# A change to a kernel

A Trainium2 kernel in raw Bass. Each change is traced through the code before it is run; then its result is given, and at the end why.

## The inputs

From the reference program:

~~~python
D_MODEL = 1024
BATCH = 1
SEQ = 512
DEPTH = 2
DEC_BATCH = 1
DEC_SEQ = 512
PAST_LEN = 128
GRID_W = 64
EPS = 1e-6
MLA_HEADS = 8
QK_NOPE = 64
QK_ROPE = 32
V_DIM = 64
Q_LORA = 256
KV_LORA = 256
ROPE_THETA = 10000.0
ATTN_BLOCK = 128
MLA_WIDTH = MLA_HEADS * V_DIM
NA_HEADS = 8
NA_DIM = 64
NA_WIN_H = 8
NA_WIN_W = 16
NA_WIDTH = NA_HEADS * NA_DIM
MIX0_WIDTH = MLA_WIDTH + NA_WIDTH
IN0_SIZES = (Q_LORA, KV_LORA, QK_ROPE, NA_WIDTH, NA_WIDTH, NA_WIDTH, MIX0_WIDTH)
IN0_WIDTH = sum(IN0_SIZES)
ML_HEADS = 4
ML_INNER = 2 * D_MODEL
ML_DIM = ML_INNER // ML_HEADS
ML_CONV = 5
QKV_BLOCK = 4
QKV_NB = ML_INNER // QKV_BLOCK
ML_CHUNK = 128
N_EVEN = (DEPTH + 1) // 2
N_ODD = DEPTH // 2
kernel_name = 'hybrid_mla_natten_mlstm_encoder'
~~~

The reference program's inputs, by name, type and shape:

~~~text
x_prompt: float32 [1, 512, 1024]
x_sample: float32 [1, 512, 1024]
c_prompt: float32 [1, 1024]
c_sample: float32 [1, 1024]
g_norm: float32 [2, 1024]
w_ada: float32 [2, 1024, 3072]
b_ada: float32 [2, 3072]
g_final: float32 [1024]
w_in0: float32 [1, 1024, 3104]
g_qlat: float32 [1, 256]
g_kvlat: float32 [1, 256]
w_uq: float32 [1, 256, 768]
w_ukv: float32 [1, 256, 1024]
na_rpb: float32 [1, 8, 15, 31]
w_out0: float32 [1, 1024, 1024]
w_in1: float32 [1, 1024, 4096]
conv_w: float32 [1, 5, 2048]
conv_b: float32 [1, 2048]
w_q: float32 [1, 512, 4, 4]
w_k: float32 [1, 512, 4, 4]
w_v: float32 [1, 512, 4, 4]
w_gate: float32 [1, 6144, 16]
b_gate: float32 [1, 16]
g_mh: float32 [1, 2048]
skip: float32 [1, 2048]
w_out1: float32 [1, 2048, 1024]
~~~

## The kernel

This version passes the check below. Parts that the changes do not touch are left out, as marked.

~~~python
import concourse.bass as bass
from concourse import mybir
F32 = mybir.dt.float32
F32R = mybir.dt.float32r
ALU = mybir.AluOpType
ACT = mybir.ActivationFunctionType
AX = mybir.AxisListType
P = 128
D = 1024
T = 512
G = 2
DC = D // P
TM = T // P
EPS = 1e-6
LAT = 256
HEADS = 8
# ... lines 17 to 19 left out
GRID_W = 64
ROWS = T // GRID_W
WIN_W = 16
INNER = 2048
IC = INNER // P
ML_H = 4
HC = IC // ML_H
ML_D = INNER // ML_H
TAPS = 5
NEG = -1e30
RPB_R, RPB_C = 15, 31
PADW = 128
BANDS = 14
VA = dict(c=(0, 16), gn=(16, 32), bada=(32, 80), gfin=(80, 88), gq=(88, 90), gkv=(90, 92), convb=(92, 108))
VB = dict(convw=(0, 80), gmh=(80, 96), skip=(96, 112))
# ... lines 35 to 41 stand in the diff
B_LAT, B_NAQK, B_NAV, B_KR = 0, 4, 12, 16
B_GATE, B_OUT0 = 17, 25
# ... lines 44 to 47 left out
def trunk(nc, xs, vec_srcs, w_ada, w_in0, w_uq, w_ukv, rpb, w_out0, w_in1, w_q, w_k, w_v, w_gate, b_gate,
          w_out1, const_in, out):
    rpb_pad = nc.dram_tensor("rpb_pad", (HEADS * RPB_R, PADW), F32, kind="Internal").ap()
    sems = {}
    def sem(name):
        if name not in sems:
            sems[name] = nc.alloc_semaphore(name)
        return sems[name]
# ... lines 56 to 58 left out
    def take(n, at=None):
        lo = free[0] if at is None else at
        if at is None:
            free[0] += (n + 7) // 8 * 8
        assert lo + n <= 53200, (lo, n)
        return nc.alloc_sbuf_tensor_at(f"at_{lo}_{n}", [P, n], F32, offset=arena_at + 4 * lo)[:, :]
    def chunks(ap, w):
        return ap.rearrange("p (c w) -> p c w", w=w)
    def take_r(name, n, at=None):
        lo = free[0] if at is None else at
        if at is None:
            free[0] += n
        assert lo + n <= 53200, (name, lo, n)
        return nc.alloc_sbuf_tensor_at(name, [P, n], F32R, offset=arena_at + 4 * lo)[:, :]
    const = take(CONST_W)
    def cst(name, rows=P):
        a, b = CONST[name]
        return const[0:rows, a:b]
    ident = cst("ident")
    vecA, vecB = take(P), take(P)
    mod = take(2 * 24 * G).rearrange("p (l c g) -> p l c g", l=2, g=G)
    scl = take(2 * DC * G).rearrange("p (l c g) -> p l c g", l=2, g=G)
# ... lines 81 to 83 left out
    Gt = chunks(take(IC * P), P)
    BDv = chunks(take(IC * P), P)
    Weff = chunks(take(2 * IC * 40), 40)
# ... lines 87 to 92 stand in the diff
    acc = take(T)
    LAYER = free[0]
# ... lines 95 to 97 left out
    rowsA, rowsB = take(P), take(P)
    siluc = take(DC * G)
# ... lines 100 to 102 left out
    X = take(3 * IC * P).rearrange("p (w c m) -> p w c m", w=3, m=P)
    wg = chunks(take(3 * IC * 16), 16)
    ada_w = chunks(take(4 * 3 * D), 3 * D)
    modrow = take(3 * D)
# ... lines 107 to 111 left out
    Pt = chunks(take(3 * T, at=LAYER), T)
    PT = chunks(take(2 * T, at=LAYER + 3 * T), T)
    T2 = chunks(take(2 * 896, at=LAYER + 5 * T), 896)
    sb = chunks(take(2 * T, at=LAYER + 5 * T + 2 * 896), T)
    sq = chunks(take(4 * T), T)
    lnv = take(T)
# ... lines 118 to 141 left out
    def pair(name, hi_at, lo_at, n=DC):
        return (chunks(take_r(name + "_hi", n * T, at=hi_at), T), chunks(take_r(name + "_lo", n * T, at=lo_at), T))
# ... lines 144 to 148 left out
    xm = chunks(take(IC * T), T)
    xc = chunks(take(IC * T), T)
    L1 = free[0]
    sq1 = chunks(take(2 * T), T)
    lnv1 = take(T)
# ... lines 154 to 157 left out
    u_H = pair("u_h", LAYER, LAYER + IC * T, n=IC)
# ... lines 159 to 162 left out
    Pd = take(2 * 1280)
    Dm = chunks(take(4 * T), T)
# ... lines 165 to 171 stand in the diff
    bnst = take(4 * 6)
    mv = take(8).rearrange("p (m k) -> p m k", k=2)
    hrs = take(4)
    hln = take(4)
    free[0] = L1
    g_rows = [take(T, at=L1 + T * (8 + n)) for n in range(14)]
    yst = chunks(take(4 * D, at=LAYER), D)
    PS = [nc.alloc_psum_tensor(f"ps{n}", [P, T], F32) for n in range(8)]
    def ps(n):
        return PS[n][:, :]
    def va(name, n=0):
        return vecA[:, VA[name][0] + n:VA[name][0] + n + 1]
    def vb(name, n=0):
        return vecB[:, VB[name][0] + n:VB[name][0] + n + 1]
    ADA = 2 * DC
    with nc.Block() as block:
        @block.sync
        def _(sp):
            sp.dma_start(const, const_in[:, :]).then_inc(sem("p_const"), 16)
            for k, (tile, row, src) in enumerate(vec_srcs):
                t = rowsA if tile == 0 else rowsB
                n = src.shape[0]
                sp.wait_ge(sem("p_zero"), 2)
                sp.dma_start(t[row:row + n, :], src).then_inc(sem("p_rows"), 16)
# ... lines 196 to 203 left out
        def _(pool):
            for w, src in enumerate((w_q, w_k, w_v)):
                pool.dma_start(Araw[:, w], src.rearrange("(c n) o i -> (n o) c i", n=32)).then_inc(sem("p_raw"), 16)
            pool.dma_start(wg, w_gate.rearrange("(c p) n -> p c n", p=P)).then_inc(sem("p_wg"), 16)
# ... lines 208 to 214 left out
            lo = GRID_W - WIN_W
            pool.dma_start(rpbt[0:120, 0:RPB_C], rpb).then_inc(sem("p_rpb"), 16)
            pool.wait_ge(sem("p_rpb"), 16)
            pool.tensor_copy(padt[0:120, lo:lo + RPB_C], rpbt[0:120, 0:RPB_C][:, ::-1]).then_inc(sem("p_pad"), 1)
# ... lines 219 to 223 left out
        def _(dve):
            def mod_rows(dve, l):
                dve.wait_ge(sem("p_ada_used"), DC * (l + 1))
                if l:
# ... lines 228 to 233 stand in the diff
            dve.tensor_copy(vecA, ps(0)[:, 0:P]).then_inc(sem("p_vec"), 1)
            dve.tensor_copy(vecB, ps(0)[:, P:2 * P]).then_inc(sem("p_vec"), 1)
            dve.wait_ge(sem("p_raw"), 48)
            blk = cst("blk").unsqueeze(2).to_broadcast([P, 32, 4])
            for w in range(3):
                for c in range(IC):
                    a = Araw[:, w, c, :].unsqueeze(1).to_broadcast([P, 32, 4])
                    dve.tensor_tensor(X[:, w, c, :].rearrange("p (n i) -> p n i", i=4), a, blk, ALU.mult)\
# ... lines 242 to 247 stand in the diff
                dve.tensor_copy(Gt[:, c], ps(c % 2)[:, 0:P]).then_inc(sem("p_folded"), 1)
                dve.tensor_copy(BDv[:, c], ps(c % 2)[:, P:2 * P]).then_inc(sem("p_folded"), 1)
                for k in range(2):
                    dve.tensor_copy(Weff[:, 2 * c:2 * c + 2, 32 * k:32 * k + 8].rearrange("p a (d j) -> p a d j", d=2),
# ... lines 252 to 263 stand in the diff
                    dve.scalar_tensor_tensor(scl[:, l, :, g], mod[:, l, DC:2 * DC, g], 1.0,
                                             vecA[:, lo + 8 * l:lo + 8 * l + 8], ALU.add, ALU.mult)\
                        .then_inc(sem("p_mod"), 1)
        @block.scalar
        def _(act):
            act.wait_ge(sem("p_vec"), 1)
            act.activation(siluc.rearrange("p (k g) -> p g k", g=G),
# ... lines 271 to 277 stand in the diff
                for k in range(DC):
                    b = DC * l + k
                    pe.wait_ge(sem(f"p_w{b % 4}"), 16 * (b // 4 + 1))
                    for n in range(6):
                        lo = 32 * (n % 4)
# ... lines 283 to 303 stand in the diff
                pe.matmul(b[:, 0:P], X[:, 1, c], X[:, 0, c], start=True, stop=True)
                pe.transpose(b[:, P:2 * P], X[:, 2, c], ident)
                pe.matmul(b[:, 2 * P:2 * P + 16], X[:, 0, c], wg[:, c], start=True, stop=False)
# ... lines 307 to 315 stand in the diff
        def cut(w, lo, n=P):
            return w[:, lo:lo + n].rearrange("(k p) n -> p k n", p=P)
# ... lines 318 to 332 left out
        return cut(w_out1[half * D:(half + 1) * D, :], j * P)
# ... lines 334 to 355 left out
        pe.matmul(o, stationary[0], moving[0], start=first, stop=False)
        pe.matmul(o, stationary[0], moving[1], start=False, stop=False)
        return pe.matmul(o, stationary[1], moving[0], start=False, stop=final)
    def pool_squares(pool, n, sqb):
        for c in range(DC):
# ... lines 361 to 363 left out
            else:
                pool.wait_ge(sem("sq_added"), DC * (n - 1) + c)
                pool.tensor_tensor(acc, acc, sqb[:, c % 2], ALU.add).then_inc(sem("sq_added"), 1)
# ... lines 367 to 377 stand in the diff
                if c >= 2:
                    dve.wait_ge(sem("h_lo"), DC * n + c - 1)
                dve.scalar_tensor_tensor(htmp[:, c % 2], xT[:, c], sclg[:, l, c:c + 1], rstd, ALU.mult, ALU.mult)\
                    .then_inc(sem("h_scaled"), 1)
            if c >= 1:
                k = c - 1
                dve.wait_ge(sem("h_hi"), DC * n + k + 1)
                dve.scalar_tensor_tensor(h[1][:, k], htmp[:, k % 2], modg[:, l, k:k + 1], h[0][:, k].bitcast(F32),
                                         ALU.add, ALU.subtract).then_inc(sem("h_lo"), 1)
    def act_h(act, n, l, h):
        for c in range(DC):
            act.wait_ge(sem("h_scaled"), DC * n + c + 1)
            act.activation(h[0][:, c], htmp[:, c % 2], ACT.Identity, bias=modg[:, l, c:c + 1]).then_inc(sem("h_hi"), 1)
    def pe_project(pe, b, out_ap, src, h_use=None):
        pe.wait_ge(sem("w_lo"), b + 1)
        for k in range(DC):
            if h_use is not None:
                pe.wait_ge(sem("h_lo"), DC * h_use + k + 1)
            last = three(pe, out_ap, (whi[:, b % PAIRS, k], wlo[:, b % PAIRS, k]), (src[0][:, k], src[1][:, k]),
                         k == 0, k == DC - 1)
        last.then_inc(sem("blk_done"), 1)
    with nc.Fori(0, G) as g:
        with nc.Block() as block:
            @block.sync
            def _(sp):
                for k in range(2):
                    for dst, w, a, e in ((uq[:, k, 0:512], w_uq, 0, NOPE), (uq[:, k, 512:768], w_uq, NOPE, QK),
                                         (ukv[:, k, 0:512], w_ukv, 0, NOPE), (ukv[:, k, 512:1024], w_ukv, NOPE, NOPE + VD)):
                        src = w[k * P:(k + 1) * P, :].rearrange("p (h d) -> p h d", h=HEADS)[:, :, a:e]
                        sp.dma_start(dst.rearrange("p (h d) -> p h d", h=HEADS), src).then_inc(sem("up_in"), 16)
                stream_weights(sp, B_GATE)
            @block.tensor
            def _(pe):
                pe.wait_ge(sem("x_in"), 16 * TM)
# ... lines 412 to 419 left out
                    last = pe.matmul(ps(4), cst("ones"), sq[:, c % 4], start=(c == 0), stop=(c == DC - 1))
# ... lines 421 to 435 left out
                                last = pe.matmul(ps(5 + n), cst("ones"), lsq[:, 2 * n + c], start=(c == 0), stop=(c == 1))
# ... lines 437 to 443 left out
            def evacuate(copy, b):
                src = ps(b % 4)
# ... lines 446 to 451 left out
                if b < B_KR:
                    return copy(navT[:, (b - B_NAV) % 2], src, 1.0)
                return copy(kr[0:32, :], src[0:32], 1.0)
# ... lines 455 to 459 left out
            def dve_copy(o, i, s):
                return nc.vector.tensor_scalar(o, i, s, None, ALU.mult)
            def act_copy(o, i, s):
                return nc.scalar.activation(o, i, ACT.Copy, scale=s)
            @block.vector
            def _(dve):
                dve.tensor_copy(modg.rearrange("p l c -> p (l c)"),
                                mod[:, :, :, bass.ds(g, 1)].rearrange("p l c a -> p (l c a)")).then_inc(sem("modg"), 1)
# ... lines 468 to 471 left out
                    dve.tensor_copy(xT[:, c], ps(c % 4)).then_inc(sem("xT_copied"), 1)
                dve.wait_ge(sem("xT_copied"), DC)
# ... lines 474 to 480 stand in the diff
                        dve_split(dve, b + PAIRS)
                        continue
                    if b == B_NAV + 3:
                        for n, rs in enumerate((lrs[:, 0], lrs[:, 1])):
                            dve.wait_ge(sem("lat_rstd"), n + 1)
                            for c in range(2):
                                dve.scalar_tensor_tensor(lat[:, 2 * n + c], lat[:, 2 * n + c],
                                                         va("gkv" if n else "gq", c), rs, ALU.mult, ALU.mult)\
# ... lines 489 to 496 left out
            def _(act):
                for c in range(DC):
                    act.wait_ge(sem("xT_copied"), c + 1)
                    if c >= 4:
                        act.wait_ge(sem("sq_summed"), c - 3)
# ... lines 502 to 508 stand in the diff
                        act_split(act, b + PAIRS)
                        continue
# ... lines 511 to 514 left out
                    if b == B_NAV:
                        for n in range(2):
                            act.wait_ge(sem("lat_ms"), n + 1)
                            act.activation(lnl[:, n], ps(5 + n), ACT.Ln, bias=cst("eps"), scale=1.0 / LAT)\
                                .then_inc(sem("lat_ln"), 1)
                        for n in range(2):
                            act.wait_ge(sem("lat_ln"), n + 1)
                            act.activation(lrs[:, n], lnl[:, n], ACT.Exp, scale=-0.5).then_inc(sem("lat_rstd"), 1)
# ... lines 523 to 529 left out
        with nc.Block() as block:
# ... lines 531 to 533 left out
            def _(act):
                for n in range(2):
                    act.wait_ge(sem("b_full"), J_QPE + n + 1)
                    act.activation(qpe[:, n], b_bank(J_QPE + n), ACT.Copy, scale=QS).then_inc(sem("b_act"), 1)
# ... lines 538 to 546 left out
            def _(dve):
                dve.wait_ge(sem("b_full"), J_KR + 1)
                dve.tensor_tensor(t1[0:32, 2], b_bank(J_KR)[0:32], cst("sin", 32), ALU.mult).then_inc(sem("b_t1"), 1)
                dve.wait_ge(sem("b_t1"), 1)
                dve.wait_ge(sem("b_t0"), 1)
                dve.tensor_tensor(kcat[64:96, 0], t0[0:32, 2], t1[0:32, 2], ALU.add).then_inc(sem("b_kpe"), 1)
                for k in range(2):
                    dve.wait_ge(sem("b_full"), J_QR + k + 1)
                    dve.tensor_tensor(t1[:, k], b_bank(J_QR + k), cst("sin"), ALU.mult).then_inc(sem("b_t1"), 1)
                for h in range(HEADS):
                    k, lo = h // 4, 32 * (h % 4)
# ... lines 558 to 570 left out
            def _(pool):
                pool.tensor_tensor(t0[0:32, 2], kr[0:32, :], cst("cos", 32), ALU.mult).then_inc(sem("b_t0"), 1)
                for k in range(2):
                    pool.wait_ge(sem("b_act"), k + 1)
                    pool.tensor_tensor(t0[:, k], qpe[:, k], cst("cos"), ALU.mult).then_inc(sem("b_t0"), 1)
# ... lines 576 to 612 left out
        UN = 2 * HEADS * TM
        with nc.Block() as block:
            SB = (0, 1, 6, 7)
            LT, LV = 2, 4
            @block.sync
            def _(sp):
                for h in range(HEADS):
                    if h >= 2:
                        sp.wait_ge(sem("c_bias"), TM * (h - 1))
                    for rr in range(2):
                        src = bass.AP(tensor=rpb_pad.tensor, offset=h * RPB_R * PADW + (1 - rr) * PADW,
# ... lines 624 to 628 left out
            def _(pool):
                band = cst("band").unsqueeze(1).to_broadcast([P, BANDS, GRID_W])
                for h in range(HEADS):
                    pool.wait_ge(sem(f"t2_in{h % 2}"), 32 * (h // 2 + 1))
                    t = T2[:, h % 2].rearrange("p (e k) -> p e k", k=GRID_W)
                    pool.tensor_tensor(t, t, band, ALU.add).then_inc(sem("t2_ready"), 1)
# ... lines 635 to 670 left out
            def _(dve):
                for i in range(UN + LV):
                    if i < UN:
                        u, m = divmod(i, TM)
                        dve.wait_ge(sem("c_s"), i + 1)
                        src = ps(SB[i % 4])
                        if u >= HEADS:
# ... lines 678 to 684 left out
                            bias = T2[:, h % 2].rearrange("p (e k) -> p e k", k=GRID_W)[:, e:e + ROWS, ::-1]
# ... lines 686 to 688 left out
                            src = sb[:, i % 2]
                        dve.tensor_reduce(nmx[:, i:i + 1], src, AX.X, ALU.max, negate=True).then_inc(sem("c_max"), 1)
                    if i >= LV:
# ... lines 692 to 694 left out
                        dve.reciprocal(rinv[:, j:j + 1], rsum[:, j:j + 1]).then_inc(sem("c_ri"), 1)
                        dve.wait_ge(sem("c_ri"), j + 1)
                        dve.wait_ge(sem("c_pv"), j + 1)
                        dve.tensor_scalar(otok[:, m, u * VD:(u + 1) * VD], ps(4 + j % 2)[:, 0:VD], rinv[:, j:j + 1],
                                          None, ALU.mult).then_inc(sem("c_o"), 1)
            @block.scalar
            def _(act):
                for i in range(UN + LT):
                    if i < UN:
# ... lines 704 to 706 left out
                        src = ps(SB[i % 4]) if i < UN // 2 else sb[:, i % 2]
# ... lines 708 to 715 left out
        def residual(n, b0, kblocks, src, l, sqb, pe_ready):
# ... lines 717 to 730 left out
            def on_dve(dve):
                for j in range(DC):
# ... lines 733 to 735 left out
                    dve.scalar_tensor_tensor(xT[:, j], ps(4 + j % 4), modg[:, l, 16 + j:17 + j], xT[:, j],
                                             ALU.mult, ALU.add).then_inc(sem("x_upd"), 1)
# ... lines 738 to 746 left out
        with nc.Block() as block:
# ... lines 748 to 774 left out
            def _(dve):
                dve_h(dve, 1, 0, h_D)
                for c in range(DC):
# ... lines 778 to 780 left out
                    dve.tensor_tensor(otmp[:, c % 2], ps(c % 2), sg0[:, c % 2], ALU.mult).then_inc(sem("d_tmp"), 1)
# ... lines 782 to 787 left out
        def pe_up(pe):
            for c in range(IC):
                if c >= 3:
                    pe.wait_ge(sem("e_conv"), TAPS * (c - 2))
                pe_project(pe, B_XM + c, ps(E_BANK + c % 3), h_E, h_use=2 if c == 0 else None)
# ... lines 793 to 799 stand in the diff
                    act.wait_ge(sem("blk_done"), B_XM + c + 1)
                    act.activation(xm[:, c], ps(E_BANK + c % 3), ACT.Copy).then_inc(sem("e_xm"), 1)
                    act_split(act, B_XM + c + PAIRS)
                if c >= 1:
                    act.wait_ge(sem("e_conv"), TAPS * c)
# ... lines 805 to 811 stand in the diff
                dve.wait_ge(sem("e_xm"), c + 1)
                if c >= 2:
                    dve.wait_ge(sem("e_xc"), c - 1)
                dve.tensor_scalar(y, src, vb("convw", 2 * IC + c), None, ALU.mult).then_inc(sem("e_conv"), 1)
                for n, t in enumerate((0, 1, 3, 4)):
                    d = t - 2
                    lo, hi = max(0, -d), T - max(0, d)
                    dve.wait_ge(sem("e_conv"), TAPS * c + n + 1)
                    dve.scalar_tensor_tensor(y[:, lo:hi], src[:, lo + d:hi + d], vb("convw", t * IC + c),
                                             y[:, lo:hi], ALU.mult, ALU.add).then_inc(sem("e_conv"), 1)
                dve_split(dve, B_XM + c + PAIRS)
        (gI, gF, gE, gL, gLF, gOnes, gBf, gBr, gB, gA, gMf, gMr, gBM, gFl) = [r[0:8, :] for r in g_rows]
        def pe_gates(pe, c):
            pe.wait_ge(sem("e_xc"), c + 1)
            for a, src in ((0, xc), (1, xm)):
                last = pe.matmul(ps(GATE_BANK)[0:40], Weff[:, 2 * c + a], src[:, c],
                                 start=(c == 0 and a == 0), stop=(c == IC - 1 and a == 1))
            if c == IC - 1:
                last.then_inc(sem("f_pre"), 1)
        def pe_gate_columns(pe):
            pe.wait_ge(sem("f_fl"), 1)
            for m in range(TM):
                pe.transpose(ps(3)[:, 16 * m:16 * m + 8], gA[:, m * P:(m + 1) * P], ident[0:8, 0:8])
                last = pe.transpose(ps(3)[:, 16 * m + 8:16 * m + 16], gFl[:, m * P:(m + 1) * P], ident[0:8, 0:8])
            last.then_inc(sem("f_cols"), 1)
            pe.wait_ge(sem("f_colc"), 1)
        def act_gates(act):
            act.wait_ge(sem("f_abs"), 1)
            act.activation(gE, gE, ACT.Exp, scale=-1.0).then_inc(sem("f_act"), 1)
            act.wait_ge(sem("f_act"), 1)
            act.activation(gL, gE, ACT.Ln, bias=cst("one", 8)).then_inc(sem("f_act"), 1)
# ... lines 843 to 849 stand in the diff
                ins.then_inc(sem("f_dve"), 1)
                dve.wait_ge(sem("f_dve"), n[0])
            def blend(o, fwd, bwd):
                link(dve.tensor_scalar(o, fwd, cst("mf", 8), None, ALU.mult))
                link(dve.scalar_tensor_tensor(o, bwd, cst("mb", 8), o, ALU.mult, ALU.add))
            dve.memset(gOnes, 1.0)
            dve.wait_ge(sem("f_pre"), 1)
# ... lines 857 to 862 stand in the diff
            dve.tensor_tensor_scan(gBf, gOnes, gLF, 0.0, ALU.mult, ALU.add)
            link(dve.tensor_tensor_scan(gBr[:, ::-1], gOnes, gLF[:, ::-1], 0.0, ALU.mult, ALU.add))
            blend(gB, gBf, gBr)
            link(dve.tensor_tensor(gA, gI, gB, ALU.subtract))
            dve.tensor_tensor_scan(gMf, gOnes, gA, 0.0, ALU.mult, ALU.max)
            link(dve.tensor_tensor_scan(gMr[:, ::-1], gOnes, gA[:, ::-1], 0.0, ALU.mult, ALU.max))
            blend(mrow[0:8, :], gMf, gMr)
            dve.tensor_tensor(gBM, gB, mrow[0:8, :], ALU.add).then_inc(sem("f_bm"), 1)
            dve.wait_ge(sem("f_cols"), 1)
            dve.tensor_copy(cols.rearrange("p m k r -> p (m k r)"), ps(3)[:, 0:64]).then_inc(sem("f_colc"), 1)
        OFF = ((0, 512, 896, 1152), (0, 128, 384, 768))
        def span(d, j):
            return (j * P, T) if d == 0 else (0, (j + 1) * P)
        def Pw(d, j):
            lo, hi = span(d, j)
            return Pd[:, 1280 * d + OFF[d][j]:1280 * d + OFF[d][j] + hi - lo]
        with nc.Block() as block:
            @block.sync
            def _(sp):
# ... lines 882 to 896 stand in the diff
                            else:
                                pe.wait_ge(sem("g_kk"), n - 5)
                        if h > 0:
                            if n < 2:
                                if h >= 2:
                                    pe.wait_ge(sem("g_u"), HC * (h - 2) + 3 + n)
# ... lines 903 to 909 left out
                        if n < 4:
                            for c in range(HC):
                                last = pe.matmul(o[:, c * P:(c + 1) * P], xm[:, h * HC + c, n * P:(n + 1) * P],
                                                 BDv[:, h * HC + c], start=True, stop=True)
                            last.then_inc(sem("g_vf"), 1)
                        else:
                            c = h * HC + n - 4
                            pe.matmul(o, Gt[:, c], xc[:, c], start=True, stop=True).then_inc(sem("g_kf"), 1)
                def maxima(h):
                    for d in range(2):
                        if h > 0:
                            pe.wait_ge(sem("g_D"), 14 * h)
                            pe.wait_ge(sem("g_den"), h)
                        r = 4 * d + h
                        lo = CONST["sel"][0] + r * P
                        last = pe.matmul(ps(2 + d), const[0:8, lo:lo + P], mrow[0:8, :], start=True, stop=True)
                    last.then_inc(sem("g_mf"), 1)
                def scores(h):
                    for j in range(TM):
                        if j == 0:
                            pe.wait_ge(sem("g_kk"), 4 * h + 4)
                        if h == 0 and j == TM - 1:
# ... lines 932 to 934 left out
                        for c in range(HC):
                            last = pe.matmul(ps(4 + j), kk[:, c, j * P:(j + 1) * P], xc[:, h * HC + c],
                                             start=(c == 0), stop=(c == HC - 1))
                        last.then_inc(sem("g_s"), 1)
                def values(h):
                    pe.wait_ge(sem("g_P"), 8 * h + 8)
                    pe.wait_ge(sem("g_v"), 4 * h + 4)
                    def weighted(d, m, o, rhs):
                        js = range(0, m + 1) if d == 0 else range(m, TM)
                        for j in js:
# ... lines 945 to 960 stand in the diff
                        n = h * HC + c
                        if c < 2:
                            pe.wait_ge(sem("g_kk"), 4 * min(h + 2, ML_H) - 1 + c)
                        else:
                            pe.wait_ge(sem("g_u"), n - 1)
                        for m in range(TM):
                            last = pe.transpose(ps(c % 2)[:, m * P:(m + 1) * P], hs[:, m, c * P:(c + 1) * P], ident)
# ... lines 968 to 975 stand in the diff
                        pe_gate_columns(pe)
                        maxima(0)
                    values(h)
                    if h + 1 < ML_H:
# ... lines 980 to 983 left out
            def _(act):
# ... lines 985 to 994 left out
                for h in range(ML_H):
                    act.wait_ge(sem("g_mf"), h + 1)
                    act.wait_ge(sem("g_Mm"), 2 * h + 2)
                    for j in range(TM):
                        if j >= 2 or h > 0:
                            act.wait_ge(sem("g_P"), 8 * h + 2 * (j - 1))
                        for d in range(2):
                            lo, hi = span(d, j)
                            a = cols[:, j, 0, 4 * d + h:4 * d + h + 1]
                            sl = Dm[:, 2 * (j % 2) + d]
                            act.activation(sl[:, j * P:(j + 1) * P], Mm[:, d, j * P:(j + 1) * P], ACT.Exp, bias=a,
                                           scale=-1.0).then_inc(sem("g_D"), 1)
                            lo, hi = (lo + P, hi) if d == 0 else (lo, hi - P)
                            if hi > lo:
                                act.activation(sl[:, lo:hi], ps(2 + d)[:, lo:hi], ACT.Exp, bias=a, scale=-1.0)\
                                    .then_inc(sem("g_D"), 1)
                    act.wait_ge(sem("g_den"), h + 1)
                    for m in range(TM):
                        act.wait_ge(sem("g_num"), 4 * h + m + 1)
                        if m or h:
                            act.wait_ge(sem("g_hs"), 4 * h + m)
# ... lines 1016 to 1025 stand in the diff
                def link(ins):
                    dves[0] += 1
                    ins.then_inc(sem("g_dve"), 1)
                    dve.wait_ge(sem("g_dve"), dves[0])
                def copy_k(h):
                    if h == 0:
                        dve.wait_ge(sem("e_xc"), IC)
                    for c in range(HC):
                        dve.wait_ge(sem("g_kf"), 4 * h + c + 1)
                        dve.tensor_copy(kk[:, c], ps(c % 2)).then_inc(sem("g_kk"), 1)
                def maxima(h):
                    dve.wait_ge(sem("g_mf"), h + 1)
                    for d in range(2):
                        mask = cst("dmb" if d else "dmf").unsqueeze(1).to_broadcast([P, TM, P])
# ... lines 1040 to 1047 stand in the diff
                    for j in range(TM):
                        dve.wait_ge(sem("g_s"), 4 * h + j + 1)
                        nD += 3 if j in (0, TM - 1) else 4
                        dve.wait_ge(sem("g_D"), nD)
                        for d in range(2):
                            lo, hi = span(d, j)
# ... lines 1054 to 1059 stand in the diff
                    dd = den.rearrange("p (d m) -> p d m", d=2)
                    fl = cols[:, :, 1, :].rearrange("p m (d h) -> p d m h", d=2)[:, :, :, h]
                    src = ps(2)[:, 0:8].rearrange("p (d m) -> p d m", d=2)
                    link(dve.scalar_tensor_tensor(dd, src, -1.0, fl, ALU.mult, ALU.max))
                    link(dve.tensor_tensor(dd, src, dd, ALU.max))
                    dve.reciprocal(dd, dd).then_inc(sem("g_den"), 1)
                    dve.wait_ge(sem("g_den"), h + 1)
                    for m in range(TM):
                        dve.wait_ge(sem("g_nf"), 4 * h + m + 1)
                        if h > 0 and m == 0:
                            dve.wait_ge(sem("g_tr"), 4 * h)
                        dve.scalar_tensor_tensor(hs[:, m], ps(4 + 2 * (m % 2) + 1), den[:, 4 + m:5 + m], nf,
                                                 ALU.mult, ALU.add).then_inc(sem("g_hs"), 1)
# ... lines 1073 to 1092 stand in the diff
            @block.sync
            def _(sp):
                stream_weights(sp, B_END)
                sp.wait_ge(sem("blk_done"), B_OUT1)
                for m in range(TM):
                    sp.dma_start(xin[:, m], xs[G - 1, m * P:(m + 1) * P, :]).then_inc(sem("x_in"), 16)
# ... lines 1099 to 1102 left out
            def _(pe):
                for c in range(IC):
# ... lines 1105 to 1109 left out
            def _(act):
                act_h(act, 3, 1, h_E)
                for c in range(IC):
# ... lines 1113 to 1119 left out
            def _(dve):
                dve_h(dve, 3, 1, h_E)
                for c in range(IC):
# ... lines 1123 to 1125 left out
                    dve.tensor_tensor(utmp[:, c % 2], xm[:, c], sg1[:, c % 2], ALU.mult).then_inc(sem("h_tmp"), 1)
# ... lines 1127 to 1129 left out
                        .then_inc(sem("h_u"), 1)
                h_dve(dve)
# ... lines 1132 to 1144 stand in the diff
                for n in range(1, 8, 2):
                    dve.wait_ge(sem("i_full"), n + 1)
                    dve.tensor_copy(yst[:, n // 2, T:D], ps(1 + n % 4)).then_inc(sem("i_ev_dve"), 1)
            @block.tensor
            def _(pe):
                for n in range(8):
# ... lines 1151 to 1155 left out
                    for c in range(4):
                        last = pe.transpose(ps(1 + n % 4)[:, c * P:(c + 1) * P], xT[:, 4 * half + c, m * P:(m + 1) * P], ident)
                    last.then_inc(sem("i_full"), 1)
            @block.sync
            def _(sp):
                for m in range(TM):
# ... lines 1162 to 1165 left out
                sp.wait_ge(sem("y_out"), 16 * TM)
                sp.wait_ge(sem("x_in"), 16 * TM)
# ... lines 1168 to 1171 left out
def constants():
    import numpy as np
    c = np.zeros((P, CONST_W), np.float32)
    def put(name, v, rows=P):
        a, b = CONST[name]
        c[0:rows, a:b] = v
# ... lines 1178 to 1183 left out
    put("perm", perm)
    put("ones", 1.0)
    inv = (np.float32(1.0) / (np.float32(10000.0) ** (np.arange(0, ROPE, 2, dtype=np.float32) / np.float32(ROPE)))).astype(np.float32)
    ang = (np.arange(T, dtype=np.float32)[:, None] * inv[None, :]).astype(np.float32)
    put("cos", np.tile(np.cos(ang).T, (8, 1)))
    put("sin", np.tile(np.sin(ang).T, (8, 1)))
    s, t = np.arange(P)[:, None], np.arange(P)[None, :]
    put("dmf", np.where(t < s, -NEG, 0.0))
    put("dmb", np.where(t > s, -NEG, 0.0))
    sel = np.zeros((8, 8, P))
    for r in range(8):
        sel[r, r, :] = 1.0
    put("sel", sel.reshape(8, 8 * P), 8)
    col, key = np.arange(P)[:, None] % GRID_W, np.arange(GRID_W)[None, ::-1]
    lo = np.clip(col - WIN_W // 2, 0, GRID_W - WIN_W)
    put("band", np.where((key >= lo) & (key < lo + WIN_W), 0.0, NEG))
    put("blk", (np.arange(P)[:, None] // 4 == np.arange(32)[None, :]).astype(np.float32))
    put("mf", (np.arange(P)[:, None] < 4).astype(np.float32))
# ... lines 1202 to 1207 stand in the diff
    import concourse.bacc as bacc
    from concourse.bass_utils import run_bass_kernel_spmd
    a = {k: np.asarray(v) for k, v in inputs.items()}
    arrays = {
        "xs": np.stack([a["x_prompt"][0], a["x_sample"][0]]),
        "cp": a["c_prompt"].reshape(8, P), "cs": a["c_sample"].reshape(8, P),
        "gn": a["g_norm"].reshape(16, P), "bada": a["b_ada"].reshape(48, P), "gfin": a["g_final"].reshape(8, P),
        "gq": a["g_qlat"].reshape(2, P), "gkv": a["g_kvlat"].reshape(2, P), "convb": a["conv_b"].reshape(16, P),
        "convw": a["conv_w"].reshape(80, P), "gmh": a["g_mh"].reshape(16, P), "skip": a["skip"].reshape(16, P),
# ... lines 1217 to 1224 left out
    out = nc.dram_tensor("out", (G, T, D), F32, kind="ExternalOutput").ap()
    rows = [(0, 0, t["cp"]), (0, 8, t["cs"]), (0, VA["gn"][0], t["gn"]), (0, VA["bada"][0], t["bada"]),
            (0, VA["gfin"][0], t["gfin"]), (0, VA["gq"][0], t["gq"]), (0, VA["gkv"][0], t["gkv"]),
            (0, VA["convb"][0], t["convb"]), (1, VB["convw"][0], t["convw"]), (1, VB["gmh"][0], t["gmh"]),
            (1, VB["skip"][0], t["skip"])]
# ... lines 1230 to 1234 left out
~~~

## The check

Each version is built for the chip and then run in the instruction-level simulator with its race detector on. The run must end, and the outputs must be finite and agree with the reference within bounds. A version can fail by a data race, a semaphore race, a deadlock, NaN or inf, wrong values, a read of memory that it has not written, or a refusal by the build. The simulator fills memory that was never written with NaN and refuses most reads of bytes that still belong to an earlier tile. The race detector takes semaphore waits and drains, with what follows from them, as order. Queue order serves between TensorE's matmuls and transposes, except in the row-tile case below; on another engine it does not order a compute instruction's write after an earlier compute instruction's read, whatever the distance. It also counts as data races, when nothing orders them, two engines on one PSUM bank and 32-partition quadrant, reads included; two matmuls from different row tiles of one tiling mode into one bank and quadrant; and two Pool instructions in which different Q7 cores both read or both write the same 16 partitions, the cores being counted from each operand's start partition. A wait on an engine's compute instruction covers its earlier compute instructions. Most reads of SBUF or PSUM bytes last written under another tensor's name are refused, padding included.

## Change 1, to the kernel above

~~~diff
--- before.py
+++ after.py
@@ -35,7 +35,7 @@
 CONST = {}
 _at = 0
 for _n, _w in (("ident", P), ("perm", P), ("ones", P), ("cos", T), ("sin", T), ("dmf", P), ("dmb", P),
-               ("sel", 8 * P), ("band", GRID_W), ("blk", 32), ("mf", 1), ("mb", 1), ("eps", 1), ("one", 1)):
+               ("sel", 8 * P), ("band", GRID_W), ("blk", 32), ("mf", 1), ("mb", 1), ("eps", 1), ("one", 1), ("mhalf", 1)):
     CONST[_n] = (_at, _at + _w)
     _at += _w
 CONST_W = _at
@@ -87,6 +87,7 @@
     xT = chunks(take(DC * T), T)
     htmp = chunks(take(2 * T), T)
     rstd = take(T)
+    warm = take(1)
     whi = take_r("w_hi", PAIRS * DC * P).rearrange("p (s k n) -> p s k n", s=PAIRS, k=DC)
     wlo = take_r("w_lo", PAIRS * DC * P).rearrange("p (s k n) -> p s k n", s=PAIRS, k=DC)
     wring = take(SLOTS * DC * P).rearrange("p (s k n) -> p s k n", s=SLOTS, k=DC)
@@ -165,7 +166,7 @@
     Mm = chunks(take(2 * T), T)
     nf = take(T)
     hs = chunks(take(4 * T), T)
-    skx = take(T)
+    denr = take(T)
     mrow = take(T)
     cols = take(64).rearrange("p (m k r) -> p m k r", m=4, k=2)
     den = take(8)
@@ -228,6 +229,12 @@
                     dve.wait_ge(sem("p_modT"), 1)
                 for n in range(6):
                     dve.tensor_copy(modrow[0:G, n * T:(n + 1) * T], ps(2 + n)[32 * (n % 4):32 * (n % 4) + G]).then_inc(sem("p_modrow"), 1)
+            def mod_columns(dve, l):
+                dve.wait_ge(sem("p_modT"), l + 1)
+                lo = VA["bada"][0] + 24 * l
+                dve.tensor_tensor(mod[:, l], ps(l)[:, 0:48].rearrange("p (c g) -> p c g", g=G),
+                                  vecA[:, lo:lo + 24].unsqueeze(2).to_broadcast([P, 24, G]), ALU.add)\
+                    .then_inc(sem("p_mod"), 1)
             dve.memset(rowsA, 0.0).then_inc(sem("p_zero"), 1)
             dve.memset(rowsB, 0.0).then_inc(sem("p_zero"), 1)
             dve.wait_ge(sem("p_vecT"), 1)
@@ -242,6 +249,7 @@
                         .then_inc(sem("p_X"), 1)
             dve.memset(Weff.rearrange("p c x -> p (c x)"), 0.0).then_inc(sem("p_weff0"), 1)
             mod_rows(dve, 0)
+            mod_columns(dve, 0)
             dve.wait_ge(sem("p_weff0"), 1)
             for c in range(IC):
                 dve.wait_ge(sem("p_fold"), c + 1)
@@ -252,12 +260,8 @@
                                     ps(c % 2)[:, 2 * P:2 * P + 32].rearrange("p (a d k j) -> p a d k j", a=2, d=2, k=2)
                                     [:, :, :, k, :]).then_inc(sem("p_folded"), 1)
             mod_rows(dve, 1)
-            dve.wait_ge(sem("p_modT"), 2)
-            lo = VA["bada"][0]
-            bias = vecA[:, lo:lo + 48].unsqueeze(2).to_broadcast([P, 48, G])
-            dve.tensor_tensor(mod.rearrange("p l c g -> p (l c) g"),
-                              ps(1)[:, 0:96].rearrange("p (c g) -> p c g", g=G), bias, ALU.add).then_inc(sem("p_mod"), 1)
-            dve.wait_ge(sem("p_mod"), 1)
+            mod_columns(dve, 1)
+            dve.wait_ge(sem("p_mod"), 2)
             lo = VA["gn"][0]
             for l in range(2):
                 for g in range(G):
@@ -271,7 +275,7 @@
                            vecA[:, 0:16].rearrange("p (g k) -> p g k", g=G), ACT.Silu).then_inc(sem("p_silu"), 1)
         @block.tensor
         def _(pe):
-            def ada(l):
+            def ada(l, between=None):
                 pe.wait_ge(sem("p_silu"), 1)
                 if l:
                     pe.wait_ge(sem("p_modrow"), 6)
@@ -283,21 +287,14 @@
                         last = pe.matmul(ps(2 + n)[lo:lo + G], siluc[:, G * k:G * k + G], ada_w[:, b % 4, n * T:(n + 1) * T],
                                          start=(k == 0), stop=(k == DC - 1))
                     last.then_inc(sem("p_ada_used"), 1)
-            def ada_T(l):
-                pe.wait_ge(sem("p_modrow"), 6 * (l + 1))
-                for c in range(3 * DC):
-                    at = G * (3 * DC * l + c)
-                    last = pe.transpose(ps(1)[:, at:at + G], modrow[0:G, c * P:(c + 1) * P], ident[0:G, 0:G])
-                last.then_inc(sem("p_modT"), 1)
-            pe.wait_ge(sem("p_const"), 16)
-            pe.wait_ge(sem("p_rows"), 16 * len(vec_srcs))
-            pe.transpose(ps(0)[:, 0:P], rowsA, ident)
-            pe.transpose(ps(0)[:, P:2 * P], rowsB, ident).then_inc(sem("p_vecT"), 1)
-            ada(0)
-            pe.wait_ge(sem("p_vec"), 2)
-            pe.wait_ge(sem("p_wg"), 16)
-            pe.wait_ge(sem("p_X"), 48)
-            for c in range(IC):
+                    if between:
+                        for c in range(IC // DC * k, IC // DC * (k + 1)):
+                            between(c)
+            def fold(c):
+                if c == 0:
+                    pe.wait_ge(sem("p_mod"), 1)
+                    pe.wait_ge(sem("p_wg"), 16)
+                    pe.wait_ge(sem("p_X"), 48)
                 if c >= 2:
                     pe.wait_ge(sem("p_folded"), 4 * (c - 1))
                 b = ps(c % 2)
@@ -307,9 +304,20 @@
                 pe.matmul(b[:, 2 * P:2 * P + 16], X[:, 1, c], wg[:, IC + c], start=False, stop=True)
                 pe.matmul(b[:, 2 * P + 16:2 * P + 32], X[:, 2, c], wg[:, 2 * IC + c], start=True, stop=True)\
                     .then_inc(sem("p_fold"), 1)
+            def ada_T(l):
+                pe.wait_ge(sem("p_modrow"), 6 * (l + 1))
+                for c in range(3 * DC):
+                    at = G * c
+                    last = pe.transpose(ps(l)[:, at:at + G], modrow[0:G, c * P:(c + 1) * P], ident[0:G, 0:G])
+                last.then_inc(sem("p_modT"), 1)
+            pe.wait_ge(sem("p_const"), 16)
+            pe.wait_ge(sem("p_rows"), 16 * len(vec_srcs))
+            pe.transpose(ps(0)[:, 0:P], rowsA, ident)
+            pe.transpose(ps(0)[:, P:2 * P], rowsB, ident).then_inc(sem("p_vecT"), 1)
+            ada(0)
+            ada_T(0)
+            ada(1, fold)
             pe.wait_ge(sem("p_folded"), 4 * IC)
-            ada_T(0)
-            ada(1)
             ada_T(1)
     prologue_sems = set(sems) | {"x_in"}
     def w_src(b):
@@ -367,11 +375,14 @@
     def pe_mean_square(pe, n, bank):
         pe.wait_ge(sem("sq_added"), DC * n)
         pe.matmul(ps(bank), cst("ones"), acc, start=True, stop=True).then_inc(sem("ms_full"), 1)
-    def act_rstd(act, n, bank, ln_t):
+    def act_root(act, n, bank, root):
+        act.activation(warm, cst("one"), ACT.Sqrt).then_inc(sem("warm"), 1)
         act.wait_ge(sem("ms_full"), n + 1)
-        act.activation(ln_t, ps(bank), ACT.Ln, bias=cst("eps"), scale=1.0 / D).then_inc(sem("ln_done"), 1)
-        act.wait_ge(sem("ln_done"), n + 1)
-        act.activation(rstd, ln_t, ACT.Exp, scale=-0.5).then_inc(sem("rstd_done"), 1)
+        act.activation(root, ps(bank), ACT.Sqrt, bias=cst("eps"), scale=1.0 / D).then_inc(sem("root_done"), 1)
+    def dve_rstd(dve, n, root):
+        dve.wait_ge(sem("root_done"), n + 1)
+        dve.reciprocal(rstd, root).then_inc(sem("rstd_done"), 1)
+        dve.wait_ge(sem("rstd_done"), n + 1)
     def dve_h(dve, n, l, h):
         for c in range(DC + 1):
             if c < DC:
@@ -474,7 +485,7 @@
                 dve.wait_ge(sem("modg"), 2)
                 for b in range(PAIRS):
                     dve_split(dve, b)
-                dve.wait_ge(sem("rstd_done"), 1)
+                dve_rstd(dve, 0, lnv)
                 dve_h(dve, 0, 0, h_A)
                 for b in range(B_GATE):
                     if b % 2 == 0:
@@ -502,7 +513,7 @@
                     act.activation(sq[:, c % 4], xT[:, c], ACT.Square).then_inc(sem("sq_done"), 1)
                 for b in range(PAIRS):
                     act_split(act, b)
-                act_rstd(act, 0, 4, lnv)
+                act_root(act, 0, 4, lnv)
                 act_h(act, 0, 0, h_A)
                 for b in range(B_GATE):
                     if b % 2:
@@ -793,7 +804,7 @@
                 if c >= 2:
                     pe_gates(pe, c - 2)
         def act_up(act):
-            act_rstd(act, 1, 0, lnv1)
+            act_root(act, 1, 0, lnv1)
             act_h(act, 2, 1, h_E)
             for c in range(IC + 1):
                 if c < IC:
@@ -805,7 +816,7 @@
                     act.activation(xc[:, c - 1], yconv[:, (c - 1) % 2], ACT.Silu, bias=va("convb", c - 1))\
                         .then_inc(sem("e_xc"), 1)
         def dve_up(dve):
-            dve.wait_ge(sem("rstd_done"), 2)
+            dve_rstd(dve, 1, lnv1)
             dve_h(dve, 2, 1, h_E)
             for c in range(IC):
                 src, y = ps(E_BANK + c % 3), yconv[:, c % 2]
@@ -843,7 +854,7 @@
         def act_floor(act):
             act.wait_ge(sem("f_bm"), 1)
             act.activation(gFl, gBM, ACT.Exp, scale=-1.0).then_inc(sem("f_fl"), 1)
-        def dve_gates(dve):
+        def dve_gates(dve, meanwhile):
             n = [0]
             def link(ins):
                 n[0] += 1
@@ -857,6 +868,7 @@
             link(dve.tensor_scalar(gF, ps(GATE_BANK)[32:40], bif[0:8, 1:2], None, ALU.add))
             dve.scalar_tensor_tensor(gE, gF, -1.0, gF, ALU.mult, ALU.max).then_inc(sem("f_abs"), 1)
             dve.tensor_scalar(gI, ps(GATE_BANK)[0:8], bif[0:8, 0:1], None, ALU.add).then_inc(sem("f_gI"), 1)
+            meanwhile()
             dve.wait_ge(sem("f_gI"), 1)
             dve.wait_ge(sem("f_act"), 2)
             link(dve.scalar_tensor_tensor(gLF, gF, 0.0, gL, ALU.min, ALU.subtract))
@@ -882,15 +894,23 @@
                 stream_weights(sp, B_Z)
             @block.gpsimd
             def _(pool):
-                pool.wait_ge(sem("e_xc"), IC)
-                for n in range(IC):
-                    if n >= 1:
-                        pool.wait_ge(sem("g_u"), n)
-                    pool.tensor_scalar(skx, xc[:, n], vb("skip", n), None, ALU.mult).then_inc(sem("g_skx"), 1)
+                for h in range(ML_H):
+                    pool.wait_ge(sem("g_s"), 4 * h + 4)
+                    for c in range(HC):
+                        n = h * HC + c
+                        pool.tensor_scalar(xc[:, n], xc[:, n], vb("skip", n), None, ALU.mult)\
+                            .then_inc(sem("g_skx"), 1)
+                    pool.wait_ge(sem("g_mv"), 4 * h + 4)
+                    pool.tensor_scalar(hln, mv[:, :, 1], cst("eps"), None, ALU.add).then_inc(sem("g_ln"), 1)
+                    pool.wait_ge(sem("g_ln"), h + 1)
+                    pool.tensor_tensor(hrs, hln, cst("mhalf").to_broadcast([P, TM]), ALU.pow).then_inc(sem("g_rs"), 1)
             @block.tensor
             def _(pe):
                 def prep(h):
                     for n in range(8):
+                        if h == 0 and n == 4:
+                            pe_gates(pe, IC - 2)
+                            pe_gates(pe, IC - 1)
                         if h == 0 and n >= 2:
                             if n - 2 < 4:
                                 pe.wait_ge(sem("g_v"), n - 1)
@@ -945,16 +965,27 @@
                             lo = m * P - span(d, j)[0]
                             last = pe.matmul(o, Pw(d, j)[:, lo:lo + P], rhs(j), start=(j == js[0]), stop=(j == js[-1]))
                         return last
-                    for m in range(TM):
+                    for n in range(TM):
                         for d in range(2):
-                            last = weighted(d, m, ps(2)[:, 4 * d + m:4 * d + m + 1], lambda j: cst("ones")[:, 0:1])
-                    last.then_inc(sem("g_denf"), 1)
+                            j = n if d == 0 else TM - 1 - n
+                            lo, hi = span(d, j)
+                            last = pe.matmul(ps(2 + d)[32 * d:32 * d + 1, lo:hi], cst("ones")[:, 0:1], Pw(d, j),
+                                             start=(n == 0), stop=(n == TM - 1))
+                    last.then_inc(sem("g_denr"), 1)
                     for m in range(TM):
                         if m >= 2:
                             pe.wait_ge(sem("g_hs"), 4 * h + m - 1)
                         for d in range(2):
                             last = weighted(d, m, ps(4 + 2 * (m % 2) + d), lambda j: Vt[:, j])
                         last.then_inc(sem("g_num"), 1)
+                        if m == 0:
+                            pe.wait_ge(sem("g_denc"), 2 * h + 2)
+                            for d in range(2):
+                                for k in range(TM):
+                                    at = TM * d + k
+                                    last = pe.transpose(ps(2)[:, at:at + 1], denr[32 * d:32 * d + 1, k * P:(k + 1) * P],
+                                                        cst("ones")[32 * d:32 * d + 1, 0:1])
+                            last.then_inc(sem("g_denf"), 1)
                 def back(h):
                     pe.wait_ge(sem("g_hn"), 4 * h + 4)
                     for c in range(HC):
@@ -968,8 +999,6 @@
                         last.then_inc(sem("g_tr"), 1)
                 pe_up(pe)
                 prep(0)
-                pe_gates(pe, IC - 2)
-                pe_gates(pe, IC - 1)
                 for h in range(ML_H):
                     scores(h)
                     if h == 0:
@@ -1016,10 +1045,6 @@
                         act.activation(nf, ps(4 + 2 * (m % 2)), ACT.Copy, scale=den[:, m:m + 1]).then_inc(sem("g_nf"), 1)
                     if h + 1 < ML_H:
                         copy_v(h + 1)
-                    act.wait_ge(sem("g_mv"), 4 * h + 4)
-                    act.activation(hln, mv[:, :, 1], ACT.Ln, bias=cst("eps")).then_inc(sem("g_ln"), 1)
-                    act.wait_ge(sem("g_ln"), h + 1)
-                    act.activation(hrs, hln, ACT.Exp, scale=-0.5).then_inc(sem("g_rs"), 1)
             @block.vector
             def _(dve):
                 dves = [0]
@@ -1040,8 +1065,7 @@
                         dve.tensor_tensor(chunks(Mm[:, d], P), chunks(ps(2 + d), P), mask, ALU.add)\
                             .then_inc(sem("g_Mm"), 1)
                 dve_up(dve)
-                copy_k(0)
-                dve_gates(dve)
+                dve_gates(dve, lambda: copy_k(0))
                 maxima(0)
                 for h in range(ML_H):
                     nD = 14 * h
@@ -1054,6 +1078,9 @@
                             dve.scalar_tensor_tensor(Pw(d, j), ps(4 + j)[:, lo:hi], ML_D ** -0.5,
                                                      Dm[:, 2 * (j % 2) + d, lo:hi], ALU.mult, ALU.mult)\
                                 .then_inc(sem("g_P"), 1)
+                    dve.wait_ge(sem("g_denr"), h + 1)
+                    for d in range(2):
+                        dve.tensor_copy(denr[32 * d:32 * d + 1, :], ps(2 + d)[32 * d:32 * d + 1]).then_inc(sem("g_denc"), 1)
                     dve.wait_ge(sem("g_denf"), h + 1)
                     if h:
                         dve.wait_ge(sem("g_nf"), 4 * h)
@@ -1073,20 +1100,19 @@
                         dve.wait_ge(sem("g_hs"), 4 * h + m + 1)
                         link(dve.bn_stats(bnst[:, 6 * m:6 * m + 6], hs[:, m]))
                         dve.bn_aggr(mv[:, m], bnst[:, 6 * m:6 * m + 6]).then_inc(sem("g_mv"), 1)
-                    if h + 1 < ML_H:
-                        copy_k(h + 1)
                     dve.wait_ge(sem("g_mv"), 4 * h + 4)
                     dve.wait_ge(sem("g_rs"), h + 1)
                     for m in range(TM):
                         dve.tensor_scalar(hs[:, m], hs[:, m], mv[:, m, 0:1], hrs[:, m:m + 1], ALU.subtract, ALU.mult)\
                             .then_inc(sem("g_hn"), 1)
                     if h + 1 < ML_H:
+                        copy_k(h + 1)
                         maxima(h + 1)
                     for c in range(HC):
                         n = h * HC + c
                         dve.wait_ge(sem("g_tr"), n + 1)
                         dve.wait_ge(sem("g_skx"), n + 1)
-                        dve.scalar_tensor_tensor(xm[:, n], ps(c % 2), vb("gmh", n), skx, ALU.mult, ALU.add)\
+                        dve.scalar_tensor_tensor(xm[:, n], ps(c % 2), vb("gmh", n), xc[:, n], ALU.mult, ALU.add)\
                             .then_inc(sem("g_u"), 1)
         with nc.Block() as block:
             h_pe, h_dve, h_act = residual(2, B_OUT1, 2, u_H, 1, sq1, lambda pe: pe.wait_ge(sem("h_u"), IC))
@@ -1132,13 +1158,13 @@
         with nc.Block() as block:
             @block.scalar
             def _(act):
-                act_rstd(act, 2, 0, lnv1)
+                act_root(act, 2, 0, lnv1)
                 for n in range(0, 8, 2):
                     act.wait_ge(sem("i_full"), n + 1)
                     act.activation(yst[:, n // 2, 0:T], ps(1 + n % 4), ACT.Copy).then_inc(sem("i_ev_act"), 1)
             @block.vector
             def _(dve):
-                dve.wait_ge(sem("rstd_done"), 3)
+                dve_rstd(dve, 2, lnv1)
                 for c in range(DC):
                     dve.scalar_tensor_tensor(xT[:, c], xT[:, c], va("gfin", c), rstd, ALU.mult, ALU.mult)\
                         .then_inc(sem("y_scaled"), 1)
@@ -1202,6 +1228,7 @@
     put("mb", (np.arange(P)[:, None] >= 4).astype(np.float32))
     put("eps", EPS)
     put("one", 1.0)
+    put("mhalf", -0.5)
     return c
 def kernel(**inputs):
     import numpy as np
~~~

### Trace

**Step 1. Hunks.**
- CONST gains "mhalf", one column.
- `warm = take(1)` is added before the weight rings.
- `skx` becomes `denr`, same size.
- The prologue DVE gets `mod_columns(l)`, reading `ps(l)[:, 0:48]` and incrementing `p_mod`. The last wait becomes `p_mod` 2.
- The prologue PE gets `ada_T(0)` into bank 0 before the folds, `fold` inside `ada(1)`, and `ada_T(1)` into bank 1.
- `act_root` and `dve_rstd` replace `act_rstd` (sems `warm`, `root_done`, `rstd_done`) at three sites.
- `dve_gates` takes `meanwhile` = `copy_k(0)`.
- Pool scales `xc` in place, then makes `hln` and `hrs` by add and `pow`.
- `pe_gates(14)` and `pe_gates(15)` move into `prep(0)` at n == 4.
- Denominators become rows in banks 2 and 3, are copied to `denr`, and are transposed into bank 2 (sems `g_denr`, `g_denc`, `g_denf`).
- ACT loses the Ln/Exp for `hrs`. `copy_k(h + 1)` moves after `g_hn`. The final add reads `xc`.

**Step 2. Space and constants.** The CONST widths sum to 2788 before and 2789 after, and `take` rounds both to 2792. `warm` adds 8 words (32 bytes). The total cannot be formed because takes are left out, and the growth is small. `put("mhalf", -0.5)` fills the new column before the const DMA.

**Step 3. Prologue, bank 0.** Can `ada_T(0)` overwrite `ps(0)` before vecA and vecB are copied? It waits for `p_modrow` 6, and DVE issues those six after the two copies; a wait on an engine's compute instruction covers its earlier compute instructions. `mod_columns(0)` waits for `p_modT` 1, and that chain also orders its read of vecA after the DVE write. Fold 0 writes bank 0 only after `p_mod` 1, so the read of `ps(0)[:, 0:48]` is over.

**Step 4. Prologue, the rest.** Folds 2k and 2k+1 follow `ada(1)`'s step k. Fold 2 waits for `p_folded` 4, fold 15 for 56. DVE, after `mod_columns(0)`, serves folds 0 to 15 before `mod_rows(1)`, which waits for `p_ada_used` 16. No cycle forms. The `ada` accumulations sit in banks 2 to 7, the folds in 0 and 1. `ada_T(1)` follows `p_folded` 64 and `p_modrow` 12, so bank 1 is free. `p_mod` 2 is met only by the two column adds, since the `scl` increments come after the wait.

**Step 5. rstd.** Does `dve.reciprocal(rstd, root)` overwrite a value that `dve_h` still reads? Call 1 waits for `root_done` 2, issued by ACT after `act_h(1)` waited for all of that use's `h_scaled`. Call 2 follows `act_h(3)` in the same way. `lnv1` is rewritten at n = 2 after ACT waited for `h_scaled` of use 2, which DVE raised after its reciprocal. `warm` is never read, and its rewrites lie behind the same chains. Closed.

**Step 6. Gates inside prep(0).** At n = 4 PE waits for `e_xc` 15 and 16, then raises `f_pre`. DVE reaches gI, then `copy_k(0)`. PE n = 4 waits for `g_v` 3, n = 6 for `g_kk` 1, n = 7 for `g_kk` 2. ACT's order in this block is left out. The old order already required all of `prep(0)`'s `g_v` before `f_pre`, so `copy_v(0)` cannot stand behind `act_gates`. No deadlock shows. Now gOnes, gF, gE and gI are written before kk. `g_rows` start at L1 + 8T; kk's offset stands in left-out lines, so its separation cannot be proved here.

**Step 7. xc in place.** Pool for h waits for `g_s` 4h+4. PE has then finished the `kf` reads of these chunks, the scores, and (through `prep(0)`) all `pe_gates` reads. DVE reads `xc[:, n]` after `g_skx` n+1: h = 0 gives 1 to 4, h = 3 gives 13 to 16. Input and output start on the same partition, so each core stays on its own slice.

**Step 8. hln, hrs.** `g_ln` h+1 stands between Pool's two instructions. The next write of hln waits for `g_mv` 4(h+1)+4, raised by DVE after it waited for `g_rs` h+1 and read hrs. mv's rewrite is also behind that `g_rs` wait. The operands are SBUF. The Trainium skill does not say whether GpSimd has `pow`; nothing printed refuses it.

**Step 9. Denominator rows.** d = 0 takes j = 0, 1, 2, 3 over columns 0:512, 128:512, 256:512, 384:512. d = 1 takes j = 3 to 0 over 0:512 down to 0:128. Both start on the full width, so later matmuls only add. The rows are `ps(2)[0:1]` and `ps(3)[32:33]`, in different banks. `g_P` 8h+8 implies that all 14 `g_D` are in, so ACT has finished with banks 2 and 3, and DVE's maxima reads came earlier. Values agree with the old column sums.

**Step 10. denr copies.** DVE waits for `g_denr` h+1, copies two rows, and raises `g_denc` to 2h+2. PE waits for that before it overwrites bank 2. The rewrite of denr at h+1 follows `g_denf` h+1. Both rows are written before they are read.

**Step 11. The transposes.** Per h:
`last = pe.transpose(ps(2)[:, at:at + 1], denr[32 * d:32 * d + 1, k * P:(k + 1) * P], cst("ones")[32 * d:32 * d + 1, 0:1])`.
For d = 0, at = 0 to 3, the operands are one row at partition 0. For d = 1, at = 4 to 7, they are one row at partition 32. The Trainium skill's TensorE page takes the row tile from where the SBUF operands start, so the first four run in row tile 0 and the last four in row tile 32, both as small-K tiles. All eight write 128 partitions of bank 2, hence all four quadrants of one bank. Does anything order at = 3 before at = 4? Both are on PE, and the only semaphore is `.then_inc(sem("g_denf"), 1)` on the last. Queue order does not serve across row tiles of one tiling mode. The PSUM page of the Trainium skill lists two TensorE writes from different row tiles of one tiling mode into one bank and quadrant as a collision. Nothing closes this. It occurs at every h, first at h = 0.

**Step 12. copy_k and back.** `back(0)` c = 0 waits for `g_kk` 7, c = 1 for 8. DVE now makes these after `g_hn`, which needs only `g_rs` and `g_mv`. No cycle shows in the printed lines.

**Step 13. Weighing.** The unordered row-tile pair of step 11 follows from the printed lines on every schedule, and the check names that case as a data race. Values alone would come out right. A lesser doubt is whether a one-row operand at partition 0 is taken as a tile of the same mode as the one at partition 32; another is `pow` on Pool, which would be a build refusal. The forecast is a data race on PSUM bank 2 between the d = 0 and d = 1 transposes.

Verdict before the run: it fails with a data race (chance of passing: 15 in 100).

### Result

The version failed with a data race.

~~~text
PsumBankConflict: PSUM bank conflict (core 0): PE WRITE(ps2) and the earlier PE WRITE(ps2) both use PSUM bank 2, partitions 0-31, and nothing orders them: the earlier instruction is PE instruction #2197 and engine PE is only synchronized with PE instructions through #2188. PSUM collision: two Tensor Engine matmuls from different row tiles (stationary operands at SBUF partitions 0 and 32, tiling mode 32x128) write the same PSUM bank quadrant (partitions 0-127 and 0-127) without ordering. The PE array runs different row tiles of one tiling mode concurrently; on trn2 this is NRT error 1004 (PSUM_COLLISION) at 4 or more fp32 columns per matmul and silently wrong sums at 1-2 columns.
Prior Instruction I-4978 :  PE Matmult out=[dt.float32@ps2_set+3:[[512, 128], [1, 1]]] in=[dt.float32@at_0_2789_49_set+256:[[2789, 1], [1, 1]], dt.float32@at_50616_512_132_set+384:[[512, 1], [1, 128]]] start_tensor_calc=True stop_tensor_calc=True is_transpose=True tile_size=(32, 128) tile_position=(0, 0) 
Current Instruction I-4979 :  PE Matmult out=[dt.float32@ps2_set+4:[[512, 128], [1, 1]]] in=[dt.float32@at_0_2789_49_set+89504:[[2789, 1], [1, 1]], dt.float32@at_50616_512_132_set+16384:[[512, 1], [1, 128]]] start_tensor_calc=True stop_tensor_calc=True is_transpose=True tile_size=(32, 128) tile_position=(32, 0) 
~~~

## Trying a fix

Step 11 found it: I-4978 is d = 0, k = 3 (ps2+3, tile_position (0, 0)), I-4979 is d = 1, k = 0 (ps2+4, (32, 0)). PE must wait for the first group's completion before the second writes bank 2.

~~~diff
--- before.py
+++ after.py
@@ -982,4 +982,7 @@
                             pe.wait_ge(sem("g_denc"), 2 * h + 2)
                             for d in range(2):
+                                if d:
+                                    last.then_inc(sem("g_dent"), 1)
+                                    pe.wait_ge(sem("g_dent"), h + 1)
                                 for k in range(TM):
                                     at = TM * d + k
~~~

The increment sits on the k = 3 transpose of d = 0 and covers its three predecessors; the wait for h + 1 counts one per head. It depends on PE alone, so it adds no cycle. maxima(h + 1) already waits for g_den behind g_denf. The new semaphore likely resets with the others between the two groups, in left-out lines. Later heads and pow's values remain unseen, so a hidden fault is the main risk. Chance of passing: 77 in 100.

The patched version passed the check.

The pass confirms that completion of the d = 0 group before the d = 1 group removes the fault, at all four heads; the patched version was not run on a chip. It cures the fault and keeps the denominator rows. It gives up the overlap of the two groups in their row tiles. That `g_dent` is reset between the two passes of `nc.Fori(0, G)` was a guess at left-out lines; the pass raised nothing against it.

## Why change 1 failed

The rule stands in the stated check and on the PSUM page that step 11 names: queue order does not serve for two TensorE writes from different row tiles of one tiling mode into one bank and quadrant. Before the change, the denominator columns in bank 2 came from matmuls over all 128 SBUF partitions, so no second row tile wrote there. A chip would likely be harmed: the outputs are one column wide, where wrong sums come silently (not run).

The trace in hindsight. The forecast of the trace was right, and step 11 decided it. Step 13's "Values alone would come out right" is likely false for a chip: the message gives "silently wrong sums at 1-2 columns", and each transpose writes one column. The message also settles step 13's tiling doubt, since both transposes run in one mode. The program was built and run, so `pow` on Pool was not refused, and the patched version's pass bears out its values. Step 6 rested on left-out lines for ACT's order and kk's offset; the passing run raised no fault there.

To carry over. When a change feeds TensorE from small slices at different 32-partition starts in one tiling mode, check that their outputs do not share a PSUM bank and quadrant without a wait or an explicit drain between them; queue order does not serve across row tiles of one tiling mode.
